# A change to a kernel

A Trainium2 kernel in raw Bass. Each change is traced through the code before it is run; then its result is given, and at the end why.

## The inputs

From the reference program:

~~~python
D_MODEL = 1024
BATCH = 1
SEQ = 512
DEPTH = 2
N_A = DEPTH // 2
N_B = DEPTH - N_A
POOL_WINDOWS = (2, 4, 8, 16)
POOL_GROUP = D_MODEL // len(POOL_WINDOWS)
N_HEADS = 16
HEAD_DIM = 64
N_KV_GROUPS = 4
HEADS_PER_GROUP = N_HEADS // N_KV_GROUPS
CMP_STRIDE = 16
CMP_LEN = 2 * CMP_STRIDE
CMP_HIDDEN = 128
SLC_BLOCK = 64
N_SELECT = 16
WINDOW = 512
Q_BLOCK = 64
N_BRANCH = 3
ROPE_THETA = 500000.0
ROT_DIM = HEAD_DIM // 4
D_FF = 2816
CONV_W = 3
PLE_DIM = 256
EPS = 1e-6
NEG = -1e30
FORCE_SCORE = 1e4
N_Q_HEADS = 8
N_KV_HEADS = 2
GROUP = N_Q_HEADS // N_KV_HEADS
WINDOW_2 = 128
ATTN_BLOCK = WINDOW_2
Q_WIDTH = N_Q_HEADS * HEAD_DIM
KV_WIDTH = N_KV_HEADS * HEAD_DIM
NUM_BUCKETS = 32
MAX_DISTANCE = 128
CONV_CHANNELS = D_MODEL // 2
CONV_WIDTH = 31
EVEN_IN = Q_WIDTH + 2 * KV_WIDTH + 2 * CONV_CHANNELS
EVEN_CAT = Q_WIDTH + CONV_CHANNELS
LRU_WIDTH = D_MODEL
LRU_HEADS = 8
LRU_BLOCK = LRU_WIDTH // LRU_HEADS
LRU_CONV_WIDTH = 4
RG_LRU_C = 8.0
RMS_EPS = 1e-6
LN_EPS = 1e-5
def setup_inputs(seed=0):
    out = dict(first_inputs(seed))
    for name, value in second_inputs(seed + 1).items():
        if name != "x":
            out[name + "_2"] = value
    return out
def setup_inputs(seed=0):
    import zlib
    import numpy as np
    out = dict(_drawn_inputs(seed))
    spreads = {}
    factors = {'norm_kv': 4.431,
     'cmp_pos_k': 8.0,
     'ffn_conv_b': 2.669,
     'norm_ple': 5.079,
     'norm_ffn1_2': 4.685,
     'norm_mix_2': 3.375,
     'norm_ffn2_2': 5.568,
     'attn_sinks_2': 27.675,
     'conv_ln_g_2': 22.066,
     'conv_ln_b_2': 22.727,
     'gate_a_b_2': 47.764,
     'gate_x_b_2': 31.503,
     'norm_final_2': 22.041,
     'conv_b_b_2': 8.0,
     'lru_conv_b_2': 4.387,
     'rel_bias_2': 3.17}
    for name, (base, spread) in spreads.items():
        noise = np.random.default_rng([zlib.crc32(name.encode()), seed]).standard_normal(out[name].shape)
        drawn = base * np.exp(spread * noise) if base else spread * noise
        out[name] = jnp.asarray(drawn.astype(out[name].dtype))
    for name, factor in factors.items():
        out[name] = (out[name] * factor).astype(out[name].dtype)
    return out
~~~

## The kernel

This version passes the check below. Parts that the changes do not touch are left out, as marked.

~~~python
from contextlib import ExitStack
import concourse.bass as bass
import numpy as np
from concourse import mybir
F32 = mybir.dt.float32
F32R = mybir.dt.float32r
BF16 = mybir.dt.bfloat16
I32 = mybir.dt.int32
ALU = mybir.AluOpType
ACT = mybir.ActivationFunctionType
AX = mybir.AxisListType.X
P = 128
T = 512
NT = T // P
D = 1024
ND = D // P
DFF = 2816
NF = DFF // P
# ... lines 19 to 31 left out
TAPS = 31
PAD = 3
CC = 4
# ... lines 35 to 64 left out
J0, TILES, SEGS_BEFORE = {}, [], [0]
for _name, _jobs, _tiles, _segs in STAGES:
    J0[_name] = len(TILES)
# ... lines 68 to 73 left out
PREPS = ["start", "up0", "ple0", "kv", "up1", "ple1", "final1", "up2", "mixe", "up3", "up4", "mixo", "up5", "final2"]
GAIN = {"up0": "ffn0", "ple0": "ple0", "kv": "kv", "up1": "ffn1", "ple1": "ple1", "up2": "ffn2", "mixe": "mixe",
        "up3": "ffn3", "up4": "ffn4", "mixo": "mixo", "up5": "ffn5"}
PREP_OF = {n: i for i, n in enumerate(PREPS)}
# ... lines 78 to 85 left out
FREE0, _at = {}, 4
for _name, _, _, _ in STAGES:
    FREE0[_name] = _at
    _at += ACC_READS[_name.rstrip("0123456789")]
STAGE_ORDER = []
for _name, _, _, _ in STAGES:
# ... lines 92 to 97 left out
NEXT_PREP = {"pool": "up0", "down0": "ple0", "ple0": "kv", "wout0": "up1", "down1": "ple1", "ple1": "final1",
# ... lines 99 to 104 left out
ROPE_FREE = [FREE0["kproj"] + 5 + _r for _r in range(4)] + [None] + [FREE0["qproj"] + 1 + _r for _r in range(8)]
# ... lines 106 to 108 left out
UNIT_ORDER_ACT = (("exp", 0), ("exp", 1), ("keep", 1), ("exp", 2), ("scale", 3), ("exp", 3), ("keep", 3))
UNIT_ORDER_DVE = (("peak", 0), ("keep", 0), ("negate", 0), ("peak", 1), ("factor", 0), ("negate", 1), ("factor", 1),
                  ("scale", 0), ("peak", 2), ("scale", 1), ("negate", 2), ("keep", 2), ("scale", 2), ("peak", 3),
                  ("negate", 3))
UNITS = 2 * NH
LAM_STEPS = 18
E_SCALED0, E_TURNED0, E_PV0, E_EXP0, E_KEPT_A0, E_FAC0 = 3 * UNITS, 4 * UNITS, 4 * UNITS, 4 * UNITS, 2 * UNITS, 2 * UNITS
def unit(u):
    c, half, b = u // 4, u // 2 % 2, u % 2
# ... lines 118 to 126 stand in the diff
        for i in range(n):
            body(i)
def build(nc, a, stop_after=None):
    with ExitStack() as ctx:
        def sb(name, shape, dt=F32, to=ctx):
            return to.enter_context(nc.sbuf_tensor(name, shape, dt))
        def sem(name):
            return ctx.enter_context(nc.semaphore(name))
# ... lines 135 to 138 left out
        h_hi = sb("h_hi", [P, ND, T], F32R)
# ... lines 140 to 145 left out
        sq = sb("sq", [P, T])
        sq_sum = sb("sq_sum", [P, T])
        taps_in = sb("taps_in", [P, 2, PAD + T])
# ... lines 149 to 223 left out
        bank = [ctx.enter_context(nc.psum_tensor(f"bank{i}", [P, T], F32)) for i in range(8)]
        STAT, CONV_A, CONV_G, MISC = 4, 5, 6, 7
        scratch = nc.dram_tensor("diag_scratch", [8 * (BLOCK_F + 1)], F32, kind="Internal")
        x_loaded, vec_loaded = sem("x_loaded"), sem("vec_loaded")
# ... lines 228 to 231 left out
        seg_done = sem("seg_done")
        acc_free = sem("acc_free")
        x_ready = sem("x_ready")
        h_hi_done, h_lo_done = sem("h_hi_done"), sem("h_lo_done")
        sq_done, sq_added = sem("sq_done"), sem("sq_added")
        stat_done, root_done, rs_done = sem("stat_done"), sem("root_done"), sem("rs_done")
        seeded, tapped, silu_done, hid_done = sem("seeded"), sem("tapped"), sem("silu_done"), sem("hid_done")
# ... lines 239 to 264 left out
        def col(name, m):
            at = VC[name] + m
            return vec[:, at:at + 1] if isinstance(at, int) else vec[:, bass.ds(at, 1)]
# ... lines 268 to 273 left out
        def _(sp):
            sp.dma_start(x[:], a["x"]).then_inc(x_loaded, 16)
# ... lines 276 to 292 left out
            for stage in enabled:
                if stage in J0:
                    load_all(stage)
                if stage in ("down0", "down1"):
                    l = int(stage[-1])
                    sp.wait_ge(hid_done, NF * (l + 1))
                    sp.dma_start(taps_in[:, :, PAD:], a["p"][l]).then_inc(p_loaded, 16)
# ... lines 300 to 311 left out
                if stage == "ein":
                    sp.wait_ge(seg_done, SEG0["ein"])
# ... lines 314 to 329 left out
            else:
                sp.wait_ge(x_ready, x_before(NEXT_PREP[stop_after]) + ND)
# ... lines 332 to 334 left out
        def _(pe):
# ... lines 336 to 339 left out
            def tile_of(slot, n):
                return w_hi[slot][:, n * P:(n + 1) * P], w_lo[slot][:, n * P:(n + 1) * P]
            def stats(prep):
                n = PREP_OF[prep]
                if n == 0:
                    pe.wait_ge(const_set, 3)
                pe.wait_ge(sq_added, 9 * (n + 1))
# ... lines 347 to 353 stand in the diff
                        pe.wait_ge(w_lo_done, J0[stage] + f + 1)
                        for g in range(2):
                            pe.wait_ge(acc_free, FREE0[stage] + 2 * f + g - 3)
                            for k in range(ND):
                                if u == 0 and g == 0:
                                    pe.wait_ge(h_lo_done, H_COUNT[stage] + k + 1)
# ... lines 360 to 366 stand in the diff
                def body(i):
                    for u in range(4):
                        m, half, slot = 2 * i + u // 2, u % 2, (J0[stage] + u) % 2
                        pe.wait_ge(w_lo_done, J0[stage] + 4 * i + u + 1)
                        if half == 0:
                            pe.wait_ge(x_ready, x_before(nxt) + m - 1)
                        pe.wait_ge(act_lo_done, NF * n + HALF_F * (half + 1) + 1)
                        for k in range(HALF_F):
                            kk = half * HALF_F + k
                            mm = three(bank[u // 2][:], *tile_of(slot, k), act_hi[:, kk], act_lo[:, kk],
                                       kk == 0, kk == NF - 1)
                        mm.then_inc(seg_done, 1)
                pairs(pe, ND // 2, body)
            def ple(l):
                stage = f"ple{l}"
                stats(stage)
                def body(i):
                    for u in range(2):
                        m, slot = 2 * i + u, (J0[stage] + u) % 2
                        pe.wait_ge(w_lo_done, J0[stage] + m + 1)
                        pe.wait_ge(acc_free, FREE0[stage] + 2 * m - 3)
                        for k in range(ND):
                            if u == 0:
                                pe.wait_ge(h_lo_done, H_COUNT[stage] + k + 1)
                            mm = three(bank[2 * u][:], *tile_of(slot, k), h_hi[:, k], h_lo[:, k], k == 0, k == ND - 1)
                        mm.then_inc(seg_done, 1)
                        pe.wait_ge(acc_free, FREE0[stage] + 2 * m - 2)
                        pe.wait_ge(p_lo_done, 2 * (l + 1))
                        for k in range(2):
                            mm = three(bank[2 * u + 1][:], *tile_of(slot, ND + k), p_hi[:, k], p_lo[:, k], k == 0, k == 1)
                        mm.then_inc(seg_done, 1)
                pairs(pe, ND // 2, body)
            def dense(stage, q, hi, lo, ready, base, residual=None, after=None):
                j = J0[stage] + q
                pe.wait_ge(w_lo_done, j + 1)
                for g in range(2):
                    n = 2 * q + g
                    if residual is None:
                        pe.wait_ge(acc_free, FREE0[stage] + n - 3)
                    elif n >= 4:
                        pe.wait_ge(x_ready, x_before(residual) + n - 3)
# ... lines 408 to 411 left out
                    mm.then_inc(seg_done, 1)
# ... lines 413 to 425 left out
            def pool():
                stats("start")
                pe.wait_ge(w_lo_done, 1)
                for m in range(ND):
                    if m >= 4:
                        pe.wait_ge(x_ready, m - 3)
# ... lines 432 to 436 left out
                    mm.then_inc(seg_done, 1)
            def attention_inputs():
# ... lines 439 to 444 left out
                for q in range(2):
                    j = J0["vproj"] + q
                    pe.wait_ge(w_lo_done, j + 1)
                    for kk in range(4):
                        k = 4 * q + kk
                        for t in range(NT):
                            if k == 0:
                                pe.wait_ge(acc_free, FREE0["vproj"] + t - 3)
# ... lines 453 to 456 left out
                            if k == ND - 1 or (k == 3 and t == NT - 1):
                                mm.then_inc(seg_done, 1)
# ... lines 459 to 463 left out
                pe.wait_ge(acc_free, FREE0["gates"] - 1)
# ... lines 465 to 503 left out
            def attention():
# ... lines 505 to 557 left out
                for u in range(UNITS + 3):
                    now, back = u < UNITS, 2 <= u < UNITS + 2
# ... lines 560 to 641 left out
            def odd():
# ... lines 643 to 647 left out
                for c in range(ND):
                    for g in range(2):
                        n = 2 * c + g
                        if n < 4:
                            pe.wait_ge(acc_free, FREE0["lgate"] + n - 3)
# ... lines 653 to 655 left out
                        three(bank[n % 4][:], *tile_of(j % 2, g * ND + c), r_hi[:, c], r_lo[:, c], True, True)\
                            .then_inc(seg_done, 1)
# ... lines 658 to 660 left out
            for stage in enabled:
# ... lines 662 to 689 left out
                elif stage == "wout2":
                    pe.wait_ge(acc_free, FREE0["ogate"] + ND)
# ... lines 692 to 694 left out
        def _(act):
            def split_w(j, count=None, segs=None):
                if j >= n_jobs:
                    return
                act.wait_ge(w_loaded[j % 2], 16 * (j // 2 + 1) if count is None else count)
                if j >= 2:
                    act.wait_ge(seg_done, SEGS_BEFORE[j - 1] if segs is None else segs)
                n = TILES[j] * P
                act.activation(w_hi[j % 2][:, 0:n], w_raw[j % 2][:, 0:n], ACT.Copy).then_inc(w_hi_done, 1)
            def wait_apart(s, count):
                act.wait_ge(s, count)
                if not isinstance(count, int):
                    act.wait_ge(const_set, 3)
            def root(prep):
# ... lines 709 to 746 stand in the diff
                pairs(act, NF // 2, body)
            def glu_up(n):
                stage = f"up{n}"
                n0, j0, s0 = n * NF, J0[stage], SEG0[stage]
                def body(i):
                    for u in range(2):
# ... lines 753 to 758 stand in the diff
                        act.wait_ge(hid_done, n0 + f)
# ... lines 760 to 766 stand in the diff
                def body(i):
                    for u in range(4):
                        q, j = 4 * i + u, j0 + u
                        if isinstance(i, int):
                            split_w(j0 + q + 1)
                        else:
                            split_w(j + 1, 16 * ((j + 1) // 2 + 1) + 32 * i, s0 + q)
                        if u % 2 == 1:
# ... lines 775 to 781 stand in the diff
                    act.activation(p_hi[:, k], taps_in[:, k, PAD:], ACT.Copy).then_inc(p_hi_done, 1)
                root(stage)
                def body(i):
                    for u in range(2):
                        m, j = 2 * i + u, j0 + u
                        if isinstance(i, int):
                            split_w(j0 + m + 1)
                        else:
# ... lines 790 to 798 stand in the diff
                for m in range(ND):
                    prepare("start", m)
                split_w(0)
                root("start")
            def pool():
                split_w(1)
                for m in range(ND):
                    act.wait_ge(pool_step, POOL_U[m // 2])
                    act.activation(h_hi[:, m], pool_u[:, m // 2 % 2, m % 2], ACT.Copy).then_inc(pool_hi_done, 1)
                act.wait_ge(seg_done, ND)
                for m in range(ND):
                    prepare("up0", m)
            def attention_inputs():
                for m in range(ND):
                    act.activation(o_hi[:, m], x[:, m], ACT.Copy, scale=col("mix1", m)).then_inc(h2_hi_done, 1)
                root("kv")
# ... lines 815 to 820 left out
                act.wait_ge(acc_free, FREE0["gates"] + 2)
                act.activation(gates[:], gates[:], ACT.Sigmoid).then_inc(gates_done, 1)
                act.wait_ge(cmp_mm, 2)
                act.activation(cpos_b[:], bank[STAT][:, 256:258], ACT.Copy).then_inc(cmp_act, 1)
# ... lines 825 to 836 left out
            def attention():
# ... lines 838 to 844 left out
                def scale_last(u):
                    to = probs[u % 3][:, 6 * P:10 * P]
                    act.wait_ge(fac_done, 2 * u + 2)
                    act.activation(to, to, ACT.Copy, scale=stat4[:, u % 2, 3, 3:4]).then_inc(scaled_a, 1)
                def keep(u, kb):
# ... lines 850 to 852 left out
                    act.activation(hid[:, 1, kb * P:T], bank[5][:, kb * P:T], ACT.Copy).then_inc(kept_a, 1)
                def keep_o(c):
                    act.wait_ge(pv_done, 16 * (c + 1))
                    act.activation(o_hi[:, c], bank[6 + c % 2][:], ACT.Copy).then_inc(o_hi_done, 1)
# ... lines 857 to 859 left out
                for u in range(UNITS + 2):
                    now, back = u < UNITS, u >= 2
# ... lines 862 to 877 left out
            def residual(stage):
                nxt = NEXT_PREP[stage]
# ... lines 880 to 883 left out
            def even():
                root("mixe")
                for c in range(6):
                    split_w(J0["ein"] + c + 1)
                    if c < 4:
                        act.wait_ge(acc_free, FREE0["ein"] + 2 * c + 2)
                        act.activation(taps_in[:, c % 2, PAD:], taps_in[:, c % 2, PAD:], ACT.Sigmoid).then_inc(glu_sig, 1)
                        act.wait_ge(glu_done, c + 1)
                        act.activation(cy[:, c], glu[:, c, TAPS - 1:], ACT.Identity, bias=col("cb_b", c),
                                       scale=col("cb_w", (TAPS - 1) * CC + c)).then_inc(y_seed, 1)
# ... lines 894 to 904 left out
                for u in range(8):
                    if u + 1 < 8:
                        exps(u + 1)
                    for t in range(NT):
# ... lines 909 to 913 left out
                        act.activation(hid[:, t % 2, cols], bank[4 + t % 2][:, cols], ACT.Copy).then_inc(kept_a, 1)
                    if u % 2 == 1:
                        r = u // 2
                        act.wait_ge(pv_done, E_PV0 + 4 * u + 4)
                        act.activation(e_hi[:, r], bank[6 + r % 2][:], ACT.Copy).then_inc(o_hi_done, 1)
                for c in range(CC):
# ... lines 920 to 922 left out
                    act.activation(sq[:], cy[:, c], ACT.Square).then_inc(ln_sq, 1)
                act.wait_ge(ln_mm, 2)
                act.activation(silu_g[:], bank[STAT][:], ACT.Sqrt, bias=eps[:, 1:2], scale=1.0 / (CC * P)).then_inc(ln_act, 1)
                for c in range(CC):
                    act.wait_ge(ln_vec, CC + 2 + c)
                    act.activation(cy[:, c], cy[:, c], ACT.Silu, bias=col("ln_b", c), scale=col("ln_g", c)).then_inc(ln_act, 1)
                for c in range(CC):
                    act.wait_ge(ln_act, 2 + c)
                    act.activation(e_hi[:, CC + c], cy[:, c], ACT.Copy).then_inc(ln_hi, 1)
            def odd():
                act.wait_ge(lam_vec, 1)
                act.activation(lt[:, 1], lt[:, 0], ACT.Exp, scale=-1.0).then_inc(lam_act, 1)
                root("mixo")
                for q in range(4):
                    split_w(J0["rec"] + q + 1)
                    for g in range(2):
                        c = 2 * q + g
                        act.wait_ge(acc_free, FREE0["rec"] + c + 1)
                        act.activation(rc[:, c], taps_in[:, g, PAD:], ACT.Identity, bias=col("lru_b", c),
                                       scale=col("lru_w", 3 * ND + c)).then_inc(r_seed, 1)
                        act.wait_ge(r_tap, 3 * c + 3)
                        act.activation(r_hi[:, c], rc[:, c], ACT.Copy).then_inc(rc_hi, 1)
                split_w(J0["lgate"] + 1)
                for c in range(ND):
                    for g, (to, bias) in enumerate(((ra, "ga_b"), (ri, "gx_b"))):
                        act.wait_ge(seg_done, SEG0["lgate"] + 2 * c + g + 1)
                        act.activation(to[:, c], bank[(2 * c + g) % 4][:], ACT.Sigmoid, bias=col(bias, c)).then_inc(g_sig, 1)
# ... lines 950 to 952 left out
                def factors(hh):
                    for k in range(4):
# ... lines 955 to 957 left out
                        act.activation(expv[:, k], ra[:, c], ACT.Exp, scale=sp8[:, c:c + 1]).then_inc(lru_act, 1)
                    for k in range(4):
                        c = 4 * hh + k
                        act.wait_ge(lru_act, 12 * hh + k + 1)
                        act.activation(ra[:, c], ra[:, c], ACT.Tanh, scale=sp4[:, c:c + 1]).then_inc(lru_act, 1)
# ... lines 963 to 967 left out
                def gate_chunk(c):
                    act.wait_ge(acc_free, FREE0["ogate"] + c + 1)
                    act.activation(taps_in[:, c % 2, PAD:], taps_in[:, c % 2, PAD:], ACT.Gelu_apprx_tanh)\
                        .then_inc(gel_done, 1)
                    act.wait_ge(y_done, c + 1)
                    act.activation(r_hi[:, c], hid[:, c % 2], ACT.Copy).then_inc(y_hi, 1)
                factors(0)
                factors(1)
                for c in range(ND):
                    if c % 2 == 0 and c < 6:
                        split_w(J0["ogate"] + 2 + c // 2)
                    gate_chunk(c)
            for stage in enabled:
                if stage == "pool":
# ... lines 982 to 991 stand in the diff
                elif stage.startswith("ple"):
                    ple(int(stage[3:]))
                elif stage == "kproj":
                    attention_inputs()
                elif stage == "attn":
                    attention()
                elif stage == "final1":
                    root("final1")
                    for m in range(ND):
                        prepare("up2", m)
                elif stage == "final2":
                    root("final2")
# ... lines 1004 to 1010 left out
        def _(dve):
            def split_w(j, count=None):
                if j >= n_jobs:
                    return
                dve.wait_ge(w_hi_done, j + 1 if count is None else count)
                n = TILES[j] * P
                dve.tensor_tensor(w_lo[j % 2][:, 0:n], w_raw[j % 2][:, 0:n], w_hi[j % 2][:, 0:n].bitcast(F32),
                                  ALU.subtract).then_inc(w_lo_done, 1)
            def norm_factors(prep):
                n = PREP_OF[prep]
                dve.wait_ge(root_done, n + 1)
                dve.reciprocal(rs[:], rs[:]).then_inc(rs_done, 1)
                dve.wait_ge(rs_done, n + 1)
            def split_x(prep, m):
                dve.wait_ge(h_hi_done, H_COUNT[prep] + m + 1)
                dve.scalar_tensor_tensor(out=h_lo[:, m], in0=x[:, m], scalar=col(GAIN[prep], m),
                                         in1=h_hi[:, m].bitcast(F32), op0=ALU.mult, op1=ALU.subtract).then_inc(h_lo_done, 1)
            def add_to_x(prep, m, acc, factor):
                dve.scalar_tensor_tensor(out=x[:, m], in0=acc, scalar=factor, in1=x[:, m], op0=ALU.mult,
                                         op1=ALU.add).then_inc(x_ready, 1)
                dve.wait_ge(x_ready, x_before(prep) + m + 1)
            def start():
# ... lines 1033 to 1035 left out
                dve.memset(taps_in[:], 0.0).then_inc(acc_free, 1)
# ... lines 1037 to 1040 left out
                dve.wait_ge(x_loaded, 16)
# ... lines 1042 to 1044 left out
            def pool():
# ... lines 1046 to 1049 left out
                for g, w in enumerate(POOL_WINDOWS):
                    pair = pool_h[:, 2 * g:2 * g + 2]
                    cur = pair
                    for s in range(g + 1):
                        dve.wait_ge(pool_step, step)
                        to = pool_w[s % 2]
                        dve.tensor_tensor(to[:, :, CS:], cur[:, :, CS:], cur[:, :, CS - 2 ** s:CS - 2 ** s + T], ALU.add)\
# ... lines 1057 to 1066 left out
                    for k in range(2):
                        m = 2 * g + k
                        dve.wait_ge(pool_hi_done, m + 1)
                        dve.tensor_tensor(h_lo[:, m], pool_u[:, g % 2, k], h_hi[:, m].bitcast(F32), ALU.subtract)\
                            .then_inc(pool_lo_done, 1)
                split_w(1)
                for m in range(ND):
                    dve.wait_ge(seg_done, m + 1)
                    add_to_x("up0", m, bank[m % 4][:], col("pool_scale", m))
                for m in range(ND):
                    split_x("up0", m)
# ... lines 1078 to 1100 stand in the diff
                        dve.wait_ge(hid_done, n0 + f + 1)
                pairs(dve, NF // 2, body)
            def glu_up(n):
                stage = f"up{n}"
                n0, j0, s0 = n * NF, J0[stage], SEG0[stage]
                def body(i):
# ... lines 1107 to 1112 stand in the diff
                        dve.wait_ge(act_lo_done, n0 + f)
                        dve.tensor_tensor(hid[:, u], bank[2 * u + 1][:], rs[:], ALU.mult).then_inc(acc_free, 1)
# ... lines 1115 to 1121 stand in the diff
                factor = 1.0 if n < 2 else 0.5
                def body(i):
                    for u in range(4):
                        q = 4 * i + u
                        split_w(j0 + u + 1 if not isinstance(i, int) else j0 + q + 1, j0 + q + 2)
                        if u % 2 == 1:
                            m = 2 * i + u // 2
                            dve.wait_ge(seg_done, s0 + q + 1)
                            add_to_x(nxt, m, bank[u // 2][:], factor)
                            if nxt in GAIN:
                                split_x(nxt, m)
                pairs(dve, ND // 2, body)
            def ple(l):
                stage, nxt = f"ple{l}", NEXT_PREP[f"ple{l}"]
                j0, s0 = J0[stage], SEG0[stage]
                for k in range(2):
                    dve.wait_ge(p_hi_done, 2 * l + k + 1)
                    dve.tensor_tensor(p_lo[:, k], taps_in[:, k, PAD:], p_hi[:, k].bitcast(F32), ALU.subtract)\
                        .then_inc(p_lo_done, 1)
                norm_factors(stage)
                def body(i):
                    for u in range(2):
                        m = 2 * i + u
                        split_w(j0 + u + 1 if not isinstance(i, int) else j0 + m + 1, j0 + m + 2)
                        dve.wait_ge(seg_done, s0 + 2 * m + 1)
                        dve.tensor_tensor(ple_t[:, u], bank[2 * u][:], rs[:], ALU.mult).then_inc(acc_free, 1)
                        dve.wait_ge(seg_done, s0 + 2 * m + 2)
                        dve.wait_ge(sig_done, ND * l + m + 1)
                        dve.tensor_tensor(ple_t[:, u], bank[2 * u + 1][:], ple_t[:, u], ALU.mult).then_inc(acc_free, 1)
                        dve.wait_ge(acc_free, FREE0[stage] + 2 * m + 2)
                        add_to_x(nxt, m, ple_t[:, u], 1.0)
                pairs(dve, ND // 2, body)
                if nxt in GAIN:
                    for m in range(ND):
                        split_x(nxt, m)
            def rope_start(r, acc):
                if r >= 2:
                    dve.wait_ge(roped, r - 1)
                if r < 5:
                    dve.tensor_tensor(hid[:, r % 2], acc, rs[:], ALU.mult).then_inc(acc_free, 1)
                else:
                    dve.scalar_tensor_tensor(out=hid[:, r % 2], in0=acc, scalar=QK_SCALE, in1=rs[:], op0=ALU.mult,
                                             op1=ALU.mult).then_inc(acc_free, 1)
            def rope_end(r, out):
                dve.wait_ge(rot_done, r + 1)
# ... lines 1167 to 1176 left out
                if r == 4:
                    for half in range(2):
                        rows = slice(half * HD, (half + 1) * HD)
                        ins = dve.tensor_tensor(out[rows, :, half, 0:NCMP], t[rows, half::2], c[rows, half::2, 0:NCMP],
                                                ALU.add)
                        ins.then_inc(roped if half else kvc_done, 1)
                else:
                    dve.tensor_tensor(out, t, c, ALU.add).then_inc(roped, 1)
            def attention_inputs():
                norm_factors("kv")
                dve.memset(taps_in[:, :, PAD:], 0.0).then_inc(cmp_vec, 1)
# ... lines 1188 to 1197 left out
                dve.tensor_scalar(ang[1][:], ang[0][:], col("freq", 0), None, ALU.mult).then_inc(trig_step, 1)
                dve.wait_ge(trig_step, 3)
                dve.tensor_scalar(ang[0][:], ang[1][:], 1.0 / TWO_PI, MAGIC, ALU.mult, ALU.add).then_inc(trig_step, 1)
                dve.wait_ge(trig_step, 4)
                dve.tensor_scalar(ang[0][:], ang[0][:], -MAGIC, None, ALU.add).then_inc(trig_step, 1)
                for i, c in enumerate((C1, C2, C3)):
                    dve.wait_ge(trig_step, 5 + i)
                    dve.scalar_tensor_tensor(out=ang[2 if i == 2 else 1][:], in0=ang[0][:], scalar=-c, in1=ang[1][:],
                                             op0=ALU.mult, op1=ALU.add).then_inc(trig_step, 1)
# ... lines 1207 to 1211 left out
                dve.scalar_tensor_tensor(out=ang[3][:], in0=ang[2][:], scalar=np.pi / 2, in1=ang[0][:], op0=ALU.add,
                                         op1=ALU.add).then_inc(trig_step, 1)
# ... lines 1214 to 1216 left out
                for q in range(4):
                    for n in (2 * q, 2 * q + 1):
                        dve.wait_ge(seg_done, SEG0["kproj"] + n + 1)
# ... lines 1220 to 1239 left out
                for t in range(NT):
                    dve.wait_ge(seg_done, SEG0["vproj"] + t + 2)
                    dve.tensor_scalar(vsw[:, t], bank[t][:], rs_col[:, t:t + 1], None, ALU.mult).then_inc(acc_free, 1)
                dve.wait_ge(seg_done, SEG0["gates"] + 1)
                dve.tensor_copy(sq[0:3 * NH], bank[2][0:3 * NH]).then_inc(acc_free, 1)
                split_w(J0["qproj"])
                dve.wait_ge(seg_done, SEG0["gates"] + 2)
# ... lines 1247 to 1252 left out
                for n in range(2 * 4):
                    if n % 2 == 0 and n:
                        split_w(J0["qproj"] + n // 2 + 1)
                    dve.wait_ge(seg_done, SEG0["qproj"] + n + 1)
# ... lines 1257 to 1335 left out
            def scale(u, t):
# ... lines 1337 to 1348 left out
            def residual(stage):
                nxt = NEXT_PREP[stage]
# ... lines 1351 to 1362 left out
            def even():
# ... lines 1364 to 1396 left out
                def conv_taps(first, end):
                    for i in range(first, end):
                        c, tap = todo[i]
# ... lines 1400 to 1425 left out
                for u in range(8):
# ... lines 1427 to 1430 left out
                    dve.tensor_tensor(st[:, 2], st[:, 2], st[:, 0], ALU.add).then_inc(fac_done, 1)
# ... lines 1432 to 1443 left out
                for c in range(CC):
                    dve.scalar_tensor_tensor(out=cy[:, c], in0=bank[STAT][:], scalar=-1.0 / (CC * P), in1=cy[:, c],
                                             op0=ALU.mult, op1=ALU.add).then_inc(ln_vec, 1)
# ... lines 1447 to 1454 left out
            def odd():
# ... lines 1456 to 1479 left out
                for q in range(4):
                    split_w(J0["rec"] + q + 1)
                    for c in (2 * q, 2 * q + 1):
                        dve.wait_ge(seg_done, SEG0["rec"] + c + 1)
                        src = taps_in[:, c % 2]
                        dve.tensor_tensor(src[:, PAD:], bank[c % 4][:], rs[:], ALU.mult).then_inc(acc_free, 1)
                        dve.wait_ge(r_seed, c + 1)
                        for i, tap in enumerate((2, 1, 0)):
                            if i:
                                dve.wait_ge(r_tap, 3 * c + i)
                            dve.scalar_tensor_tensor(out=rc[:, c], in0=src[:, tap:tap + T], scalar=col("lru_w", tap * ND + c),
                                                     in1=rc[:, c], op0=ALU.mult, op1=ALU.add).then_inc(r_tap, 1)
# ... lines 1492 to 1495 left out
                for hh in range(2):
# ... lines 1497 to 1501 left out
                    for k in range(4):
# ... lines 1503 to 1505 left out
                        dve.tensor_scalar(expv[:, k], expv[:, k], 1.0, None, ALU.add).then_inc(lru_vec, 1)
# ... lines 1507 to 1512 left out
                        dve.tensor_scalar(ra[:, c], expv[:, k], -1.0, 1.0, ALU.mult, ALU.add).then_inc(lru_vec, 1)
                        dve.wait_ge(lru_vec, n + 5)
                        dve.tensor_tensor_scan(rc[:, c], ra[:, c], ri[:, c], 0.0, ALU.mult, ALU.add).then_inc(lru_vec, 1)
                for c in range(ND):
                    if c % 2 == 0 and c < 6:
                        split_w(J0["ogate"] + 2 + c // 2)
                    dve.wait_ge(seg_done, SEG0["ogate"] + c + 1)
                    dve.tensor_tensor(taps_in[:, c % 2, PAD:], bank[c % 4][:], rs[:], ALU.mult).then_inc(acc_free, 1)
                    dve.wait_ge(gel_done, c + 1)
                    dve.wait_ge(lru_vec, 56)
                    dve.tensor_tensor(hid[:, c % 2], taps_in[:, c % 2, PAD:], rc[:, c], ALU.mult).then_inc(y_done, 1)
                    dve.wait_ge(y_hi, c + 1)
                    dve.tensor_tensor(r_lo[:, c], hid[:, c % 2], r_hi[:, c].bitcast(F32), ALU.subtract).then_inc(y_lo, 1)
            for stage in enabled:
                if stage == "pool":
# ... lines 1528 to 1537 stand in the diff
                elif stage.startswith("ple"):
                    ple(int(stage[3:]))
                elif stage == "kproj":
                    attention_inputs()
                elif stage == "attn":
                    attention()
                elif stage == "final1":
                    final("final1", "final1", x_ready, x_before("up2"))
                    for m in range(ND):
                        split_x("up2", m)
# ... lines 1548 to 1556 left out
        def _(pool):
            def clear(prep):
                n = PREP_OF[prep]
                if n:
                    pool.wait_ge(stat_done, n)
                pool.memset(sq_sum[:], 0.0).then_inc(sq_added, 1)
            def add(prep, m):
                n = PREP_OF[prep]
                pool.wait_ge(sq_done, ND * n + m + 1)
                pool.wait_ge(sq_added, 9 * n + m + 1)
                pool.tensor_tensor(sq_sum[:], sq_sum[:], sq[:], ALU.add).then_inc(sq_added, 1)
# ... lines 1568 to 1571 left out
            def split_hidden(n):
                def body(i):
                    for u in range(2):
                        f = 2 * i + u
                        pool.wait_ge(act_hi_done, NF * n + f + 1)
                        pool.tensor_tensor(act_lo[:, f], hid[:, u], act_hi[:, f].bitcast(F32), ALU.subtract)\
                            .then_inc(act_lo_done, 1)
                pairs(pool, NF // 2, body)
            def down(n):
                prep = NEXT_PREP[f"down{n}"]
# ... lines 1582 to 1595 left out
            def layer_norm_sums():
                pool.wait_ge(y_tap, 2 * (TAPS - 1) * 2)
                pool.tensor_copy(sq[:], cy[:, 0]).then_inc(ln_add, 1)
                for c in range(1, CC):
                    pool.wait_ge(ln_add, c)
                    pool.tensor_tensor(sq[:], sq[:], cy[:, c], ALU.add).then_inc(ln_add, 1)
                for c in range(CC):
                    pool.wait_ge(ln_sq, c + 1)
                    if c == 0:
                        pool.tensor_copy(sq_sum[:], sq[:]).then_inc(ln_add, 1)
                    else:
                        pool.wait_ge(ln_add, 4 + c)
                        pool.tensor_tensor(sq_sum[:], sq_sum[:], sq[:], ALU.add).then_inc(ln_add, 1)
# ... lines 1609 to 1661 left out
def interleaved(a, b):
    t = np.stack([tiles(a), tiles(b)], 1)
    n, _, p, k, m = t.shape
# ... lines 1665 to 1752 left out
~~~

## The check

Each version is built for the chip and then run in the instruction-level simulator with its race detector on. The run must end, and the outputs must be finite and agree with the reference within bounds. A version can fail by a data race, a semaphore race, a deadlock, NaN or inf, wrong values, a read of memory that it has not written, or a refusal by the build. The simulator fills memory that was never written with NaN and refuses most reads of bytes that still belong to an earlier tile. The race detector takes semaphore waits and drains, with what follows from them, as order. Queue order serves between TensorE's matmuls and transposes, except in the row-tile case below; on another engine it does not order a compute instruction's write after an earlier compute instruction's read, whatever the distance. It also counts as data races, when nothing orders them, two engines on one PSUM bank and 32-partition quadrant, reads included; two matmuls from different row tiles of one tiling mode into one bank and quadrant; and two Pool instructions in which different Q7 cores both read or both write the same 16 partitions, the cores being counted from each operand's start partition. A wait on an engine's compute instruction covers its earlier compute instructions. Most reads of SBUF or PSUM bytes last written under another tensor's name are refused, padding included.

## Change 1, to the kernel above

~~~diff
--- before.py
+++ after.py
@@ -118,9 +118,11 @@
     return c, half, b, 2 * (c // 4) + half, 2 * c + half
 def x_before(prep):
     return ND * (PREP_OF[prep] - 1)
-def pairs(eng, n, body):
+def pairs(eng, n, body, peel=0):
     if n > 2:
-        with eng.Fori(0, n - 1) as i:
+        for i in range(peel):
+            body(i)
+        with eng.Fori(peel, n - 1) as i:
             body(i)
         body(n - 1)
     else:
@@ -347,7 +349,6 @@
                 pe.matmul(bank[STAT][:], ones[:], sq_sum[:], start=True, stop=True).then_inc(stat_done, 1)
             def up(n):
                 stage = f"up{n}"
-                stats(stage)
                 def body(i):
                     for u in range(2):
                         f, slot = 2 * i + u, (J0[stage] + u) % 2
@@ -360,7 +361,9 @@
                                 mm = three(bank[2 * u + g][:], *tile_of(slot, g * ND + k), h_hi[:, k], h_lo[:, k],
                                            k == 0, k == ND - 1)
                             mm.then_inc(seg_done, 1)
-                pairs(pe, NF // 2, body)
+                            if isinstance(i, int) and 2 * f + g == 0:
+                                stats(stage)
+                pairs(pe, NF // 2, body, peel=1)
             def down(n):
                 stage, nxt = f"down{n}", NEXT_PREP[f"down{n}"]
                 pe.wait_ge(acc_free, FREE0[stage])
@@ -709,38 +712,48 @@
                 n = PREP_OF[prep]
                 act.wait_ge(stat_done, n + 1)
                 act.activation(rs[:], bank[STAT][:], ACT.Sqrt, bias=eps[:, 0:1], scale=1.0 / D).then_inc(root_done, 1)
+            def wait_x(prep, m):
+                n = PREP_OF[prep]
+                act.wait_ge(sq_added, 9 * n + m + 1)
+                if n:
+                    wait_apart(x_ready, x_before(prep) + m + 1)
+                else:
+                    act.wait_ge(x_loaded, 16)
+            def hi_of_x(prep, m):
+                act.activation(h_hi[:, m], x[:, m], ACT.Copy, scale=col(GAIN[prep], m)).then_inc(h_hi_done, 1)
+            def square(prep, m):
+                act.activation(sq[:], x[:, m], ACT.Square).then_inc(sq_done, 1)
             def prepare(prep, m):
-                n = PREP_OF[prep]
-                if n == 0:
-                    if m == 0:
-                        act.wait_ge(x_loaded, 16)
+                if prep in GAIN:
+                    if isinstance(m, int):
+                        act.wait_ge(x_ready, x_before(prep) + m + 1)
+                    else:
+                        wait_x(prep, m)
+                    hi_of_x(prep, m)
+                    if isinstance(m, int):
+                        act.wait_ge(sq_added, 9 * PREP_OF[prep] + m + 1)
                 else:
-                    if not isinstance(m, int):
-                        act.wait_ge(sq_added, 9 * n + m + 1)
-                    wait_apart(x_ready, x_before(prep) + m + 1)
-                if prep in GAIN:
-                    act.activation(h_hi[:, m], x[:, m], ACT.Copy, scale=col(GAIN[prep], m)).then_inc(h_hi_done, 1)
-                if isinstance(m, int):
-                    act.wait_ge(sq_added, 9 * n + m + 1)
-                act.activation(sq[:], x[:, m], ACT.Square).then_inc(sq_done, 1)
+                    wait_x(prep, m)
+                square(prep, m)
             def conv_up(l):
                 stage = f"up{l}"
                 n0, j0, s0 = l * NF, J0[stage], SEG0[stage]
+                split_w(j0 + 1)
+                root(stage)
                 def body(i):
                     for u in range(2):
-                        f, j = 2 * i + u, j0 + u
-                        if isinstance(i, int):
-                            split_w(j0 + f + 1)
-                        else:
-                            split_w(j + 1, 16 * ((j + 1) // 2 + 1) + 16 * i, s0 + 2 * f)
-                        for g in range(2):
-                            if g == 0:
-                                act.wait_ge(hid_done, n0 + f)
-                            wait_apart(acc_free, FREE0[stage] + 2 * f + g + 1)
+                        f, j = 2 * i + u, j0 + u + 2
+                        if not isinstance(i, int):
+                            split_w(j, 16 * (j // 2 + 1) + 16 * i, s0 + 2 * f + 2)
+                        elif f < NF - 1:
+                            split_w(j0 + f + 2)
+                        act.wait_ge(hid_done, n0 + f)
+                        for g in (1, 0):
+                            wait_apart(acc_free, FREE0[stage] + 2 * f + 2)
                             act.activation(bank[CONV_A + g][:], taps_in[:, g, PAD:], ACT.Identity,
                                            bias=col(f"conv{l}_b", g * NF + f), scale=col(f"conv{l}_2", g * NF + f))\
                                 .then_inc(seeded, 1)
-                        act.wait_ge(tapped, 4 * (n0 + f) + 4)
+                        act.wait_ge(tapped, 4 * (n0 + f) + 3)
                         act.activation(silu_g[:], bank[CONV_G][:], ACT.Silu).then_inc(silu_done, 1)
                         wait_apart(hid_done, n0 + f + 1)
                         act.activation(act_hi[:, f], hid[:, u], ACT.Copy).then_inc(act_hi_done, 1)
@@ -753,6 +766,8 @@
                         f, j = 2 * i + u, j0 + u
                         if isinstance(i, int):
                             split_w(j0 + f + 1)
+                            if f == 0:
+                                root(stage)
                         else:
                             split_w(j + 1, 16 * ((j + 1) // 2 + 1) + 16 * i, s0 + 2 * f)
                         act.wait_ge(acc_free, FREE0[stage] + 2 * f + 1)
@@ -760,7 +775,7 @@
                         act.activation(silu_g[:], taps_in[:, u, PAD:], ACT.Silu).then_inc(silu_done, 1)
                         wait_apart(hid_done, n0 + f + 1)
                         act.activation(act_hi[:, f], hid[:, u], ACT.Copy).then_inc(act_hi_done, 1)
-                pairs(act, NF // 2, body)
+                pairs(act, NF // 2, body, peel=1)
             def down(n):
                 stage, nxt = f"down{n}", NEXT_PREP[f"down{n}"]
                 j0, s0 = J0[stage], SEG0[stage]
@@ -775,7 +790,7 @@
                             prepare(nxt, 2 * i + u // 2)
                 pairs(act, ND // 2, body)
             def ple(l):
-                stage = f"ple{l}"
+                stage, nxt = f"ple{l}", NEXT_PREP[f"ple{l}"]
                 j0, s0 = J0[stage], SEG0[stage]
                 act.wait_ge(p_loaded, 16 * (l + 1))
                 for k in range(2):
@@ -790,9 +805,13 @@
                             split_w(j + 1, 16 * ((j + 1) // 2 + 1) + 16 * i, s0 + 2 * m)
                         act.wait_ge(acc_free, FREE0[stage] + 2 * m + 1)
                         act.activation(ple_t[:, u], ple_t[:, u], ACT.Sigmoid).then_inc(sig_done, 1)
+                        wait_x(nxt, m)
+                        square(nxt, m)
                 pairs(act, ND // 2, body)
-                for m in range(ND):
-                    prepare(NEXT_PREP[stage], m)
+                if nxt in GAIN:
+                    act.wait_ge(seg_done, SEGS_BEFORE[J0[stage] + ND])
+                    for m in range(ND):
+                        hi_of_x(nxt, m)
             def start():
                 act.wait_ge(const_set, 3)
                 act.wait_ge(vec_loaded, 48)
@@ -982,10 +1001,8 @@
                     start()
                     pool()
                 elif stage in ("up0", "up1"):
-                    root(stage)
                     conv_up(int(stage[2:]))
                 elif stage.startswith("up"):
-                    root(stage)
                     glu_up(int(stage[2:]))
                 elif stage.startswith("down"):
                     down(int(stage[4:]))
@@ -1078,23 +1095,26 @@
             def conv_up(l):
                 stage = f"up{l}"
                 n0, j0, s0 = l * NF, J0[stage], SEG0[stage]
+                split_w(j0 + 1)
+                norm_factors(stage)
                 def body(i):
                     for u in range(2):
                         f = 2 * i + u
-                        split_w(j0 + u + 1 if not isinstance(i, int) else j0 + f + 1, j0 + f + 2)
                         for g in range(2):
                             dve.wait_ge(seg_done, s0 + 2 * f + g + 1)
                             dve.tensor_tensor(taps_in[:, g, PAD:], bank[2 * u + g][:], rs[:], ALU.mult).then_inc(acc_free, 1)
-                        for tap in (1, 0):
-                            for g in range(2):
-                                if tap == 1:
-                                    dve.wait_ge(seeded, 2 * (n0 + f) + g + 1)
-                                else:
-                                    dve.wait_ge(tapped, 4 * (n0 + f) + g + 1)
-                                acc, back = bank[CONV_A + g][:], 2 - tap
-                                dve.scalar_tensor_tensor(out=acc, in0=taps_in[:, g, PAD - back:PAD - back + T],
-                                                         scalar=col(f"conv{l}_{tap}", g * NF + f), in1=acc,
-                                                         op0=ALU.mult, op1=ALU.add).then_inc(tapped, 1)
+                        if not isinstance(i, int) or f < NF - 1:
+                            split_w(j0 + u + 2 if not isinstance(i, int) else j0 + f + 2, j0 + f + 3)
+                        for n, (tap, g) in enumerate(((1, 1), (1, 0), (0, 1), (0, 0))):
+                            if tap == 1:
+                                dve.wait_ge(seeded, 2 * (n0 + f) + n + 1)
+                            else:
+                                dve.wait_ge(tapped, 4 * (n0 + f) + n - 1)
+                            acc, back = bank[CONV_A + g][:], 2 - tap
+                            dve.scalar_tensor_tensor(out=acc, in0=taps_in[:, g, PAD - back:PAD - back + T],
+                                                     scalar=col(f"conv{l}_{tap}", g * NF + f), in1=acc,
+                                                     op0=ALU.mult, op1=ALU.add).then_inc(tapped, 1)
+                        dve.wait_ge(tapped, 4 * (n0 + f) + 4)
                         dve.wait_ge(silu_done, n0 + f + 1)
                         dve.wait_ge(act_lo_done, n0 + f)
                         dve.tensor_tensor(hid[:, u], bank[CONV_A][:], silu_g[:], ALU.mult).then_inc(hid_done, 1)
@@ -1107,6 +1127,8 @@
                     for u in range(2):
                         f = 2 * i + u
                         split_w(j0 + u + 1 if not isinstance(i, int) else j0 + f + 1, j0 + f + 2)
+                        if isinstance(i, int) and f == 0:
+                            norm_factors(stage)
                         dve.wait_ge(seg_done, s0 + 2 * f + 1)
                         dve.tensor_tensor(taps_in[:, u, PAD:], bank[2 * u][:], rs[:], ALU.mult).then_inc(acc_free, 1)
                         dve.wait_ge(seg_done, s0 + 2 * f + 2)
@@ -1115,7 +1137,7 @@
                         dve.wait_ge(acc_free, FREE0[stage] + 2 * f + 2)
                         dve.wait_ge(silu_done, n0 + f + 1)
                         dve.tensor_tensor(hid[:, u], hid[:, u], silu_g[:], ALU.mult).then_inc(hid_done, 1)
-                pairs(dve, NF // 2, body)
+                pairs(dve, NF // 2, body, peel=1)
             def down(n):
                 stage, nxt = f"down{n}", NEXT_PREP[f"down{n}"]
                 j0, s0 = J0[stage], SEG0[stage]
@@ -1528,10 +1550,8 @@
                     start()
                     pool()
                 elif stage in ("up0", "up1"):
-                    norm_factors(stage)
                     conv_up(int(stage[2:]))
                 elif stage.startswith("up"):
-                    norm_factors(stage)
                     glu_up(int(stage[2:]))
                 elif stage.startswith("down"):
                     down(int(stage[4:]))
~~~

### Trace

1. Hunks in order.
- `pairs`: adds `peel`; the first trips run with integer `i`, then `Fori(peel, n - 1)`.
- PE `up`: `stats(stage)` moves behind group 0; peel 1. Touches bank[0], bank[STAT]=4, `stat_done`.
- ACT `prepare` is split into `wait_x`, `hi_of_x`, `square`. Touches `sq`, `h_hi`, `sq_added`, `x_ready`.
- ACT `conv_up`: `split_w` one job earlier, `root` inside, seeds in order g=1,0, silu after `tapped` +3. Banks 5 and 6.
- ACT `glu_up`: `root` after the first `split_w`; peel 1.
- ACT `ple`: squares inside the loop; `h_hi` after it, behind `seg_done`.
- ACT dispatch: the `root` calls go.
- DVE `conv_up`: `split_w` ahead and behind the two scalings, taps reordered, a new `tapped` +4 wait.
- DVE `glu_up` and dispatch: `norm_factors` moves inside; peel 1.

2. `pairs` with NF//2 = 11: peeled i=0, symbolic i=1..9, integer i=10, so each trip runs once. Unpeeled users run 0..9, then 10. Loops are per engine and meet only through semaphores whose values come from f, so mixed peeling leaves the counts equal.

3. `stats` in PE: `isinstance(i, int) and 2 * f + g == 0` holds only at i=0, u=0, g=0; at i=10, f is 20 or 21. One `stat_done` per stage. Can group 0 finish without `rs`? It needs `w_lo_done` J0+1, made by an earlier stage, `acc_free` FREE0-3, met by earlier stages' counts, and `h_lo_done`, made by `split_x` before the up stage. None of these needs this stage's `root`, so there is no cycle.

4. The removed order: `stats` used to put `sq_added >= 9*(n+1)` before the first write of bank[0], covering all of the previous stage's `add_to_x` reads. What covers bank[0] now?
- up0: in DVE `pool` all eight `add_to_x` precede `split_x("up0", 0)`, and group 0's k=0 waits for `h_lo_done` H_COUNT+1. Covered.
- up2: `split_x("up2", m)` follows `final` on DVE. Covered.
- up4 after down3: adds and `split_x` interleave, so `h_lo_done` for k=0 proves only chunk 0. Bank[0]'s last reader is `add_to_x` for m=6 (q=13), and PE's m=7 wait shows six chunks only. But `pe.wait_ge(w_lo_done, J0[stage] + f + 1)` needs DVE's `split_w` at q=15, issued after the add of m=6; a wait on an engine's compute instruction covers its earlier compute instructions. Covered.
- Bank[1], read for m=7: group 0 at k=7 waits for chunk 7's `h_lo_done`, after `add_to_x(7)`. Covered.
- up1, up3, up5 follow the wout stages, whose `residual` bodies are left out. The bank there depends on unseen lines; nothing printed shows it open.

5. Bank[4] and `rs`: the `stats` matmul still waits for all nine `sq_added` steps, so every square and every `x_ready` is behind it, as are earlier DVE reads of `rs`. `root` waits for `stat_done` n+1, and `reciprocal` for `root_done`. DVE's first scaling in `conv_up` and `glu_up` follows `norm_factors`, which ends in a wait on `rs_done`.

6. ACT `conv_up` splits. Prologue: `split_w(j0 + 1)` waits for `SEGS_BEFORE[j0]`, hence for the old reader of that slot. Body f: the real job is j0+f+2. Symbolic f=2i+u, j=j0+u+2: the load count 16*(j//2+1)+16i equals 16*((j+2i)//2+1), and the segment count s0+2f+2 means job f is finished, the last user of the slot. At f=19 the job is j0+21; at f=20, j0+22, the next stage's first; f=21 issues none. `down` starts at j0+q+1, its second job. No job is doubled or missed.

7. DVE splits: symbolic `split_w(j0+u+2, j0+f+3)` waits for job j0+f+2's hi half, and slot parity is u. The f<NF-1 guard matches ACT's. Cycle at f=0: ACT waits for `seg_done` s0+2; PE job 0 needs, of the splits, only `w_lo_done` j0+1. DVE's scaling needs the same segments, then `w_hi_done` j0+3 from ACT's split. PE job 1 needs `w_lo_done` j0+2 from the prologue. A middle trip has the same one-job lead. It runs.

8. Conv sequence at f. ACT waits for `hid_done` n0+f, so bank 5's read by f-1's `hid` product and bank 6's silu read (through `silu_done`, awaited by DVE) are over, as is DVE's read of `silu_g`. Both seeds wait for `acc_free` FREE0+2f+2, so both halves of `taps_in` are written. Seeds: bank 6 first, count 2(n0+f)+1; bank 5 second, +2. DVE n=0 is (1,1), needing +1, bank 6; n=1 is (1,0), needing +2, bank 5. n=2 is (0,1), needing `tapped` +1; n=3 is (0,0), needing +2. Each follows its own predecessor.

9. Does silu read bank 6 early, or collide? `tapped` +3 is n=2, the last writer of bank 6. The overlapping n=3 is in bank 5, as is the second seed beside DVE's n=0 in bank 6. The banks differ.

10. The fourth tap is no longer implied by silu. `dve.wait_ge(tapped, 4 * (n0 + f) + 4)` precedes the `hid` product: it orders the read of bank 5, the next trip's overwrite of `taps_in`, and SP's `p` load, which waits for `hid_done` NF*(l+1). The seeds' reads of `taps_in` lie behind DVE's `seeded` waits. `hid[:, u]` still waits for `act_lo_done` n0+f, past its reader at f-2.

11. `glu_up` at i=0: ACT `split_w(j0+1)`, then `root`; DVE the same, then `norm_factors`. PE supplies `stat_done` after group 0, needing neither. Symbolic trips 1..9 keep the old formulas.

12. ACT `ple` body m: sigmoid, then `sq_added` 9n+m+1 and `x_ready` m+1. DVE's `add_to_x(m)` needs `sig_done` m+1 (already issued) and `seg_done` of job m, whose weights were split in the trip before. Could Pool block? `clear` needs only `stat_done` n, reached by ple's own `stats`; `add(m)` needs this square. Pool's stage body is left out. At m=7 the count 9n+8 is clear plus seven adds, which agrees. `sq` is rewritten only after Pool's previous add.

13. `hi_of_x` after ple: all eight `x_ready` waits are behind ACT in program order, and `SEGS_BEFORE[J0+ND]` covers PE's last read of `h_hi`. Only ple0→kv takes it, as final1 is not in `GAIN`. DVE writes `h_lo` after `h_hi_done`, behind the same wait.

14. `prepare` for "start": not in `GAIN`, n=0, so `sq_added` m+1, then `x_loaded`. Gained preps with integer m keep `x_ready`, hi, `sq_added`, square. Symbolic ones keep both waits, with `const_set` last. In `conv_up` the added `wait_apart` keeps that spacing. The loop name `n` in DVE's body hides nothing used there. New operands keep their engines and memories, so they stay legal.

15. Weighing: no printed line gives a fault. The riskiest access is PE's write of bank[0] in group 0 ahead of `stats`; after down3 it is closed by the `w_lo_done` wait, whose split follows the last bank[0] read. The same access after the wout stages rests on lines left out and is the main doubt. A pass is forecast.

Verdict before the run: it passes the check (chance of passing: 84 in 100).

### Result

The version passed the check.

## Why change 1 passed

A near version failed with a data race:

~~~text
RaceCondition: Single-core race (core 0)
WRITE(h_hi) without proper synchronization with prior op READ(h_hi) which is PE instruction #1668, but this WRITE is only synchronized with PE instructions through #1665.
Prior Instruction I-1412 :  PE Matmult out=[dt.float32@bank2_set:[[512, 128], [1, 512]]] in=[dt.float32r@h_hi_set:[[4096, 128], [1, 512]], dt.float32r@w_lo0_set:[[2048, 128], [1, 128]]] start_tensor_calc=False stop_tensor_calc=False tile_size=(128, 128) tile_position=(0, 0) 
[cut]
~~~

From that version to this one (the hunks that bear on the fault; one other is left out):

~~~diff
--- before.py
+++ after.py
@@ -713,18 +713,27 @@
                 act.wait_ge(stat_done, n + 1)
                 act.activation(rs[:], bank[STAT][:], ACT.Sqrt, bias=eps[:, 0:1], scale=1.0 / D).then_inc(root_done, 1)
+            def wait_x(prep, m):
+                n = PREP_OF[prep]
+                act.wait_ge(sq_added, 9 * n + m + 1)
+                if n:
+                    wait_apart(x_ready, x_before(prep) + m + 1)
+                else:
+                    act.wait_ge(x_loaded, 16)
+            def hi_of_x(prep, m):
+                act.activation(h_hi[:, m], x[:, m], ACT.Copy, scale=col(GAIN[prep], m)).then_inc(h_hi_done, 1)
+            def square(prep, m):
+                act.activation(sq[:], x[:, m], ACT.Square).then_inc(sq_done, 1)
             def prepare(prep, m):
-                n = PREP_OF[prep]
-                if n == 0:
-                    if m == 0:
-                        act.wait_ge(x_loaded, 16)
+                if prep in GAIN:
+                    if isinstance(m, int):
+                        act.wait_ge(x_ready, x_before(prep) + m + 1)
+                    else:
+                        wait_x(prep, m)
+                    hi_of_x(prep, m)
+                    if isinstance(m, int):
+                        act.wait_ge(sq_added, 9 * PREP_OF[prep] + m + 1)
                 else:
-                    if not isinstance(m, int):
-                        act.wait_ge(sq_added, 9 * n + m + 1)
-                    wait_apart(x_ready, x_before(prep) + m + 1)
-                if prep in GAIN:
-                    act.activation(h_hi[:, m], x[:, m], ACT.Copy, scale=col(GAIN[prep], m)).then_inc(h_hi_done, 1)
-                if isinstance(m, int):
-                    act.wait_ge(sq_added, 9 * n + m + 1)
-                act.activation(sq[:], x[:, m], ACT.Square).then_inc(sq_done, 1)
+                    wait_x(prep, m)
+                square(prep, m)
             def conv_up(l):
                 stage = f"up{l}"
@@ -797,6 +806,11 @@
                         act.wait_ge(acc_free, FREE0[stage] + 2 * m + 1)
                         act.activation(ple_t[:, u], ple_t[:, u], ACT.Sigmoid).then_inc(sig_done, 1)
-                        prepare(NEXT_PREP[stage], m)
+                        wait_x(nxt, m)
+                        square(nxt, m)
                 pairs(act, ND // 2, body)
+                if nxt in GAIN:
+                    act.wait_ge(seg_done, SEGS_BEFORE[J0[stage] + ND])
+                    for m in range(ND):
+                        hi_of_x(nxt, m)
             def start():
                 act.wait_ge(const_set, 3)
@@ -1159,7 +1173,8 @@
                         dve.wait_ge(acc_free, FREE0[stage] + 2 * m + 2)
                         add_to_x(nxt, m, ple_t[:, u], 1.0)
-                        if nxt in GAIN:
-                            split_x(nxt, m)
                 pairs(dve, ND // 2, body)
+                if nxt in GAIN:
+                    for m in range(ND):
+                        split_x(nxt, m)
             def rope_start(r, acc):
                 if r >= 2:
~~~

In the stage `ple0`, every PE job m reads all eight chunks: `three(bank[2 * u][:], *tile_of(slot, k), h_hi[:, k], h_lo[:, k], k == 0, k == ND - 1)`. The next stage's inputs go to the same `h_hi`. Of the next stage's preparation, the passing version leaves only `wait_x` and `square` in ACT's loop. It then waits with `act.wait_ge(seg_done, SEGS_BEFORE[J0[stage] + ND])`, which counts all 16 segments of the stage, before any `hi_of_x`. DVE's `split_x` calls also stand after the loop, each behind `h_hi_done`.

The near version called `prepare(NEXT_PREP[stage], m)` inside the loop, so `h_hi[:, m]` was overwritten while later jobs still had to read it. Its message reports exactly a WRITE of `h_hi` ordered with PE only through #1665, against a read in PE #1668. The read's output `bank2_set` fits `bank[2 * u]` at u = 1, so the likely pair is an odd job's matmul and a `kv` write.

The deciding rule comes from the message and the check: a write needs semaphore order after another engine's read. The code adds that no job may lose its inputs midway. On a chip, later jobs could multiply the wrong `h_hi` (not run).

The trace in hindsight. The forecast was right. Step 13 decided the near version's risk: it names `SEGS_BEFORE[J0+ND]` as covering PE's last read of `h_hi`. Step 15 ranked the early bank[0] write higher; step 4 closes that for up0, up2 and up4.

Two side statements are false. Step 7, "slot parity is u": the job is j0+u+2, so the slot is (j0+u) % 2. Step 14, "the added `wait_apart`": the call stood there already, and only its count changed, from `2 * f + g + 1` to `2 * f + 2`.

Step 4 for up1, up3 and up5, and step 12 on Pool, rested on left-out lines. The pass settles both doubts for the simulator only.

To carry over. When preparation of the next stage's operand is moved into the current stage's loop, check whether later jobs still read that buffer in full. Writes must then be ordered after the last job's reads of that buffer, as here by a wait for its completion count, while work on separate buffers such as the squares may stay inside.
